# A change to a kernel

A Trainium2 kernel in Tile. Each change is traced through the code before it is run; then its result is given, and at the end why.

## The reference

~~~python
import jax, jax.numpy as jnp
from jax import lax
import numpy as np
D_MODEL = 1024
BATCH = 1
SEQ = 1024
DEPTH = 1
DEC_BATCH = 8
DEC_SEQ = 1
PAST_LEN = 8192
PAGE_SIZE = 128
D_A = D_MODEL
CHUNK = 128
N_GROUPS_A = D_A // CHUNK
GD_A = D_A // N_GROUPS_A
D_B = D_MODEL
POOL_WINDOWS = (2, 4, 8, 16)
N_GROUPS_B = len(POOL_WINDOWS)
GD_B = D_B // N_GROUPS_B
POOL_BUF = max(POOL_WINDOWS) - 1
PLE_DIM = 256
EPS = 1e-6
SPLITS = (D_A, 2 * D_A, 3 * D_A, 3 * D_A + D_B, 3 * D_A + 2 * D_B, 3 * D_A + 2 * D_B + D_MODEL)
D_IN = 3 * D_A + 2 * D_B + 2 * D_MODEL
kernel_name = "gated_chunk_gmlp_pool_hybrid_step"
def _rmsnorm(x, g):
    x32 = x.astype(jnp.float32)
    r = x32 * lax.rsqrt(jnp.mean(x32 * x32, axis=-1, keepdims=True) + EPS)
    return (r * g.astype(jnp.float32)).astype(x.dtype)
def _layernorm(x, g, b):
    x32 = x.astype(jnp.float32)
    mu = jnp.mean(x32, axis=-1, keepdims=True)
    xc = x32 - mu
    r = xc * lax.rsqrt(jnp.mean(xc * xc, axis=-1, keepdims=True) + EPS)
    return (r * g.astype(jnp.float32) + b.astype(jnp.float32)).astype(x.dtype)
def _chunk_spatial_mix(vn, w_s, b_s):
    bn, L, _ = vn.shape
    pad = (-L) % CHUNK
    vp = jnp.pad(vn, ((0, 0), (0, pad), (0, 0)))
    nc = (L + pad) // CHUNK
    vp = vp.reshape(bn, nc, CHUNK, N_GROUPS_A, GD_A)
    w = jnp.tril(w_s)
    s = jnp.einsum('hts,bcshd->bcthd', w, vp) + jnp.transpose(b_s)[None, None, :, :, None]
    return s.reshape(bn, nc * CHUNK, D_A)[:, :L]
def _pool_branch(xb, prev, pos0, w_lin, scale):
    bn, L, _ = xb.shape
    ext = jnp.concatenate([prev, xb], axis=1)
    e32 = ext.astype(jnp.float32)
    cs = jnp.concatenate([jnp.zeros_like(e32[:, :1]), jnp.cumsum(e32, axis=1)], axis=1)
    pos = pos0 + jnp.arange(L, dtype=jnp.int32)
    x32 = xb.astype(jnp.float32)
    outs = []
    for g, w in enumerate(POOL_WINDOWS):
        sl = slice(g * GD_B, (g + 1) * GD_B)
        win_sum = (cs[:, POOL_BUF + 1:POOL_BUF + 1 + L, sl]
                   - cs[:, POOL_BUF + 1 - w:POOL_BUF + 1 - w + L, sl])
        cnt = jnp.minimum(pos + 1, w).astype(jnp.float32)[None, :, None]
        outs.append(win_sum / cnt - x32[..., sl])
    pooled = jnp.stack(outs, axis=2).astype(xb.dtype)
    mixed = jnp.einsum('blgc,gcd->blgd', pooled, w_lin).reshape(bn, L, D_B) * scale
    return mixed, ext[:, -POOL_BUF:]
def _layer(h, p, prev_pool, pos0, pre_g, w_in, ln_g, ln_b, w_s, b_s, w_pool, pool_scale,
           w_pa, w_pb, w_out, post_g, w_ple, w_pg, ple_in_g, ple_out_g):
    L = h.shape[1]
    xn = _rmsnorm(h, pre_g)
    proj = jnp.einsum('bld,de->ble', xn, w_in)
    u, v, z_a, x_b, z_b, g_a, g_b = jnp.split(proj, SPLITS, axis=-1)
    u = jax.nn.gelu(u)
    vn = _layernorm(jax.nn.gelu(v), ln_g, ln_b)
    y_a = u * _chunk_spatial_mix(vn, w_s, b_s) * jax.nn.silu(z_a)
    pooled, new_pool = _pool_branch(x_b, prev_pool, pos0, w_pool, pool_scale)
    y_b = pooled * jax.nn.silu(z_b)
    m = (jax.nn.sigmoid(g_a) * jnp.einsum('ble,ed->bld', y_a, w_pa)
         + jax.nn.sigmoid(g_b) * jnp.einsum('ble,ed->bld', y_b, w_pb))
    h = h + _rmsnorm(jnp.einsum('bld,de->ble', m, w_out), post_g)
    e = jnp.einsum('blp,pd->bld', p, w_ple)
    gate = jax.nn.sigmoid(jnp.einsum('bld,de->ble', _rmsnorm(h, ple_in_g), w_pg))
    h = h + _rmsnorm(gate * e, ple_out_g)
    start = ((L - 1) // CHUNK) * CHUNK
    return h, vn[:, start:], new_pool
def setup_inputs(seed: int = 0) -> dict:
    key = jax.random.key(seed)
    ks = jax.random.split(key, 32)
    f32 = jnp.float32
    nrm = lambda k, shape, s: jax.random.normal(k, shape, f32) * s
    return {
        "x_prompt": nrm(ks[0], (BATCH, SEQ, D_MODEL), 1.0),
        "x_sample": nrm(ks[1], (DEC_BATCH, DEC_SEQ, D_MODEL), 1.0),
        "state_pool": nrm(ks[2], (DEPTH, DEC_BATCH, POOL_BUF, D_B), 1.0),
        "p_prompt": nrm(ks[3], (DEPTH, BATCH, SEQ, PLE_DIM), 1.0),
        "p_sample": nrm(ks[4], (DEPTH, DEC_BATCH, DEC_SEQ, PLE_DIM), 1.0),
        "pre_g": 1.0 + nrm(ks[5], (DEPTH, D_MODEL), 0.02),
        "w_in": nrm(ks[6], (DEPTH, D_MODEL, D_IN), D_MODEL ** -0.5),
        "ln_g": 1.0 + nrm(ks[7], (DEPTH, D_A), 0.02),
        "ln_b": nrm(ks[8], (DEPTH, D_A), 0.02),
        "w_s": nrm(ks[9], (DEPTH, N_GROUPS_A, CHUNK, CHUNK), CHUNK ** -0.5),
        "b_s": 1.0 + nrm(ks[10], (DEPTH, N_GROUPS_A, CHUNK), 0.02),
        "w_pool": nrm(ks[11], (DEPTH, N_GROUPS_B, GD_B, GD_B), GD_B ** -0.5),
        "pool_scale": 1.0 + nrm(ks[12], (DEPTH, D_B), 0.02),
        "w_pa": nrm(ks[13], (DEPTH, D_A, D_MODEL), D_A ** -0.5),
        "w_pb": nrm(ks[14], (DEPTH, D_B, D_MODEL), D_B ** -0.5),
        "w_out": nrm(ks[15], (DEPTH, D_MODEL, D_MODEL), D_MODEL ** -0.5),
        "post_g": 1.0 + nrm(ks[16], (DEPTH, D_MODEL), 0.02),
        "w_ple": nrm(ks[17], (DEPTH, PLE_DIM, D_MODEL), PLE_DIM ** -0.5),
        "w_pg": nrm(ks[18], (DEPTH, D_MODEL, D_MODEL), D_MODEL ** -0.5),
        "ple_in_g": 1.0 + nrm(ks[19], (DEPTH, D_MODEL), 0.02),
        "ple_out_g": 1.0 + nrm(ks[20], (DEPTH, D_MODEL), 0.02),
    }
def reference(x_prompt, x_sample, state_pool, p_prompt, p_sample, pre_g, w_in, ln_g, ln_b,
              w_s, b_s, w_pool, pool_scale, w_pa, w_pb, w_out, post_g, w_ple, w_pg,
              ple_in_g, ple_out_g):
    hp, hs = x_prompt, x_sample
    pv_list, pp_list, sv_list, sp_list = [], [], [], []
    for i in range(DEPTH):
        lw = (pre_g[i], w_in[i], ln_g[i], ln_b[i], w_s[i], b_s[i], w_pool[i], pool_scale[i],
              w_pa[i], w_pb[i], w_out[i], post_g[i], w_ple[i], w_pg[i], ple_in_g[i], ple_out_g[i])
        zero_prev = jnp.zeros((hp.shape[0], POOL_BUF, D_B), hp.dtype)
        hp, pv, pp = _layer(hp, p_prompt[i], zero_prev, 0, *lw)
        hs, sv, sp = _layer(hs, p_sample[i], state_pool[i], PAST_LEN, *lw)
        pv_list.append(pv); pp_list.append(pp); sv_list.append(sv); sp_list.append(sp)
    prompt_chunk_v = jnp.stack(pv_list)
    prompt_pool = jnp.stack(pp_list)
    sample_chunk_v = jnp.stack(sv_list)
    sample_pool = jnp.stack(sp_list)
    return (hp, hs, prompt_chunk_v, prompt_pool, sample_chunk_v, sample_pool)
_drawn_inputs = setup_inputs
def setup_inputs(seed=0):
    import zlib
    import numpy as np
    out = dict(_drawn_inputs(seed))
    spreads = {}
    factors = {'ln_g': 8.01,
     'ln_b': 8.462,
     'b_s': 33.898,
     'pool_scale': 23.579,
     'post_g': 13.128,
     'ple_in_g': 29.597,
     'ple_out_g': 19.795}
    for name, (base, spread) in spreads.items():
        noise = np.random.default_rng([zlib.crc32(name.encode()), seed]).standard_normal(out[name].shape)
        drawn = base * np.exp(spread * noise) if base else spread * noise
        out[name] = __import__('jax').numpy.asarray(drawn.astype(out[name].dtype))
    for name, factor in factors.items():
        out[name] = (out[name] * factor).astype(out[name].dtype)
    return out
~~~

## The kernel

This version passes the check below. Parts that the changes do not touch are left out, as marked.

~~~python
from contextlib import ExitStack
import concourse.bass as bass
import concourse.tile as tile
from concourse import mybir
from concourse._compat import with_exitstack
from concourse.masks import make_identity
F32 = mybir.dt.float32
F32R = mybir.dt.float32r
BF16 = mybir.dt.bfloat16
AF = mybir.ActivationFunctionType
ALU = mybir.AluOpType
P = 128
D = 1024
NB = D // P
SEQ = 1024
NS = 8
T = SEQ + NS
HALF = 512
QUART = 256
WIDE = T - HALF
QT = WIDE // 2
EPS = 1e-6
POOL_BUF = 15
FAST = (1, 1, 0, 1)
# ... lines 25 to 31 stand in the diff
SCRIPT = (('r', 0), ('n',), ('r', 1), ('p',), ('y',), ('r', 2), ('r', 3), ('x', 0), ('x', 1), ('b',), ('t',), ('r', 4), ('e', 2, 0), ('r', 5), ('e', 2, 1), ('e', 3, 0), ('m',), ('e', 3, 1), ('s',), ('r', 6))
MERGED = ((0, 'P1'), (1, 'P1'), (0, 'P2'), (1, 'P2'), (2, 'P1'), (2, 'P2'), (0, 'P7'), (0, 'P6'), (1, 'P7'), (1, 'P6'), (0, 'P5'), (0, 'P3'), (1, 'P5'), (1, 'P3'), (2, 'P7'), (2, 'P6'), (0, 'P4'), (1, 'P4'), (2, 'P5'), (2, 'P3'), (2, 'P4'))
LOADS = (('s',), ('w', 1), ('x', 4), ('x', 5), ('x', 6), ('x', 7), ('p',), ('q',))
HASTE = 8.0
# ... lines 36 to 41 left out
SLOTS = 46
AHEAD = 3
U0, V0, ZA0, XB0, ZB0, GA0, GB0 = (i * D for i in range(7))
class Op:
    def __init__(self, engine, seq, at, fixed):
        self.engine, self.seq, self.at, self.fixed = engine, seq, at, fixed
        self.calls, self.spent, self.busy, self.moved, self.table = [], [], 0.0, 0.0, 0
        self.before, self.after, self.names, self.fresh = set(), [], set(), set()
        self.late, self.ready, self.waits, self.patience = None, 0.0, 0, Planner.PATIENCE
        self.push = 0.0
class View:
    STEPS = ("rearrange", "bitcast", "unsqueeze", "to_broadcast")
    def __init__(self, name, model, steps=()):
        self.name, self.model, self.steps = name, model, steps
# ... lines 56 to 68 left out
        for step in self.steps:
# ... lines 70 to 72 left out
    def __init__(self, planner, engine):
        self.planner, self.engine = planner, engine
    def __getattr__(self, method):
        return lambda *args, **kwargs: self.planner.take(self.engine, method, args, kwargs)
class Planner:
    ENGINES = ("tensor", "vector", "scalar", "gpsimd", "sync")
# ... lines 79 to 82 left out
    def __init__(self, nc, slots, queues):
        self.nc, self.slots, self.queues = nc, slots, queues
        self.ops, self.seen, self.users, self.tags = [], {}, {}, {}
        self.makers, self.made, self.place = {}, {}, {}
        self.fixed, self.open, self.clock, self.patience = True, None, 0.0, self.PATIENCE
        self.push = 0.0
        for e in self.ENGINES:
            setattr(self, e, Taker(self, e))
# ... lines 91 to 93 left out
    def slot(self, name, model, make):
        self.tags[name], self.makers[name] = "slot", make
        return View(name, model)
# ... lines 97 to 110 left out
        row, parts = dims[0]
        first, start = divmod(start, row)
# ... lines 113 to 122 left out
    def run(ap):
        n = 1
        for s, m in reversed(list(ap.ap)[0 if bass.MemoryType.DRAM in str(ap.space) else 1 :]):
            if m == 1:
                continue
            if s != n:
                break
            n *= m
        return min(n * 4e-3, 4.0)
# ... lines 132 to 162 left out
            quick = quick and self.tags.get(reads[0].tensor.name) in (None, "slot")
# ... lines 164 to 200 left out
    def apart(self):
        self.open = None
    def wanted(self):
# ... lines 204 to 214 left out
        for op in self.ops:
            op.waits = len(op.before)
# ... lines 217 to 228 left out
        ready = {e: [] for e in self.ENGINES}
# ... lines 230 to 330 left out
):
    nc = tc.nc
    cpool = ctx.enter_context(tc.tile_pool(name="consts", bufs=1))
    spool = ctx.enter_context(tc.tile_pool(name="slots", bufs=1))
    small = ctx.enter_context(tc.tile_pool(name="small", bufs=20))
    dram = ctx.enter_context(tc.tile_pool(name="spill", bufs=1, space=bass.MemoryType.DRAM))
    accp = ctx.enter_context(tc.tile_pool(name="accp", bufs=1, space=bass.MemoryType.PSUM))
    bankp = ctx.enter_context(tc.tile_pool(name="bankp", bufs=2, space=bass.MemoryType.PSUM))
    plan = Planner(nc, SLOTS, {"bank": 2})
# ... lines 340 to 344 left out
    def slot(name, shape=(P, T), dt=F32):
        n_name[0] += 1
        name, n = f"{name}_{n_name[0]}", 1
        for d in shape[1:]:
            n *= d
        model = big.rearrange("p b t -> p (b t)")[:, :n].bitcast(dt)
        if len(shape) > 2:
            dims = "abc"[: len(shape) - 1]
            model = model.rearrange(f"p ({' '.join(dims)}) -> p {' '.join(dims)}", **dict(zip(dims, shape[1:])))
        return plan.slot(name, model, lambda i: spool.tile(list(shape), dt, tag=f"slot{i}", name=name, bufs=1))
    def sm(name):
        n_name[0] += 1
        return small.tile([P, 1], F32, tag="sm", name=f"{name}_{n_name[0]}")
    def banks(i):
        return one if i == 2 else [acc[i][:, q] for q in range(2)]
    def bank(name):
        n_name[0] += 1
        return plan.tile(bankp.tile([P, 512], F32, tag="bank", name=f"{name}_{n_name[0]}"), "bank")
    acc = [plan.tile(accp.tile([P, 2, 512], F32, tag=f"acc{i}", name=f"acc{i}"), "acc") for i in range(2)]
    one = [plan.tile(accp.tile([P, 512], F32, tag=f"one{i}", name=f"one{i}"), "acc") for i in range(2)]
# ... lines 365 to 369 left out
    def split(src, hi, lo):
        nc.scalar.activation(out=hi, in_=src, func=AF.Copy)
        nc.vector.tensor_tensor(out=lo, in0=src, in1=f32(hi), op=ALU.subtract)
    def dma(out, in_, by=None):
        (by or nc.sync).dma_start(out=out, in_=in_)
    def add(out, a, b):
        nc.vector.tensor_tensor(out=out, in0=a, in1=b, op=ALU.add)
    def sub(out, a, b):
        nc.vector.tensor_tensor(out=out, in0=a, in1=b, op=ALU.subtract)
# ... lines 379 to 387 left out
    none = cpool.tile([P, NS], F32, tag="none", name="none")
    nc.gpsimd.memset(none, 0.0)
    nc = plan
# ... lines 391 to 397 stand in the diff
            nc.vector.tensor_scalar(out=so_far[:n], in0=parts[-1][:n],
                                    scalar1=EPS if len(parts) == 1 else parts[0][:n], scalar2=None, op0=ALU.add)
            parts[:] = [so_far]
        parts.append(part)
    def rstd(parts, n=P, r=None):
        t, r = sm("ms"), sm("rstd") if r is None else r
        nc.vector.tensor_scalar(out=t[:n], in0=parts[-1][:n], scalar1=EPS if len(parts) == 1 else parts[0][:n],
                                scalar2=None, op0=ALU.add)
        nc.gpsimd.tensor_tensor(out=r[:n], in0=t[:n], in1=mhalf[:n], op=ALU.pow)
        return r
    def square_sum(src, n=P, bias=0.0, scratch=None):
# ... lines 409 to 416 left out
    def quarter(kp, j):
        both = big[:, 2 * kp : 2 * kp + 2, :].rearrange("p a t -> p (a t)")
        return (both[:, 2 * HALF :] if j else both[:, : 2 * HALF]).rearrange("p (k t) -> p k t", k=2)
    class Operand:
        QUARTERS = {"B11": (0, 0), "B12": (0, 1), "B21": (1, 0), "B22": (1, 1),
                    "T1": (0, 1), "T2": (0, 1), "T3": (0, 0), "T4": (1, 0)}
        def __init__(self, name, wide=WIDE):
            self.name, self.wide, self.parts = name, wide, {}
# ... lines 425 to 448 left out
        def at(self, what, k):
            return [part[:, k % 2, :] for part in self.parts[what, k // 2]]
    class Stored(Operand):
        ROWS = {"B11": ("b", 0, 0), "B21": ("b", 1, 0), "B22": ("b", 1, 1), "T2": ("low", 0, 0),
                "T1": ("low", 0, 1), "T4": ("high", 0, 0), "T3": ("high", 0, 1)}
        def __init__(self, name, b, low, high, wide=WIDE, free=None):
            super().__init__(name, wide)
            self.src, self.raw, self.free = {"b": b, "low": low, "high": high}, {}, free or {}
        def load(self, what):
            key, i, j = self.ROWS[what]
            first = self.wide if key == "low" else HALF
            c = slice(first, first + self.wide) if j else slice(0, first)
            for kk in range(2):
                r = (4 * i + 2 * kk) * P
                w = c.stop - c.start
                if what in self.free:
                    raw = self.free[what][:, kk * 2 * w : (kk + 1) * 2 * w].rearrange("p (k t) -> p k t", k=2)
                else:
                    raw = slot(f"{self.name}{what}", (P, 2, w))
                self.raw[what, kk] = raw
                dma(raw, self.src[key][r : r + 2 * P, c].rearrange("(k p) t -> p k t", p=P))
        def cut(self, what):
            for kk in range(2):
                split(self.raw.pop((what, kk)), *self.new(what, kk))
    def sums_of(lo, hi):
        a, b, c, d = lo[:, :HALF], lo[:, HALF:], hi[:, :HALF], hi[:, HALF:]
        sub(d, d, b)
# ... lines 476 to 490 stand in the diff
            return self.kept
        def prepare(self, what):
            w = slot(f"{self.name}w", (P, 2, 4, P), F32R)
# ... lines 494 to 499 stand in the diff
                sub(s1[:, 1], s1[:, 0], self.quarter(0, 0))
                sub(s4[:, 0], self.quarter(0, 1), s1[:, 1])
                split(s1[:, 1], hi, lo)
            elif what == "S3":
                s3 = self.sums()[1][:, 1]
                sub(s3, self.quarter(0, 0), self.quarter(1, 0))
                split(s3, hi, lo)
            else:
                split(self.sums()[0 if what == "S1" else 1][:, 0], hi, lo)
            self.ready[what] = hi, lo
    class Features:
        new = staticmethod(lambda wide: turn("wide", acc) if wide else turn("one", one))
        sums = (P, 2, WIDE)
        tail = True
        @staticmethod
        def view(ps, wide):
            return ps[:, :, :QT] if wide else ps
# ... lines 517 to 521 left out
        like = staticmethod(lambda t: t.rearrange("p (q t) -> p q t", q=2))
        cut = (slice(0, QT), slice(QT, HALF))
        bank = staticmethod(lambda ps, q: ps[:, q])
        @staticmethod
        def places():
            n = turn("pair", (0, 1))
            return one[n], one[1 - n], acc[0], acc[1]
    class Tokens:
        view = staticmethod(lambda ps, wide: ps)
        pieces = staticmethod(lambda ps, wide: [(ps, slice(0, HALF))])
        sums = (P, 2, HALF)
        tail = False
        like = staticmethod(lambda t: t)
        cut = (slice(0, HALF),)
        bank = staticmethod(lambda ps, q: ps)
        places = staticmethod(lambda: (acc[1][:, 0], one[1], one[0], acc[0][:, 0]))
# ... lines 538 to 541 left out
    class Turned(Weights):
        def __init__(self, pair, name):
            self.pair, self.name, self.ready, self.kept = pair, name, {}, None
        def fetch(self):
            pass
        def quarter(self, m, k):
            t = 2 * self.pair + m
            return big[:, 4 * k : 4 * k + 4, t * P : (t + 1) * P]
    def product(form, ps, weights, operand, what, first, last, again=False):
        plan.apart()
        wide = what not in ("B11", "B21", "T4")
        (wh, wl), early = weights, plan.clock < EARLY
        terms = [(k, i) for k in range(4) for i in range(3)]
        if early:
            terms = [(k, i) for kk in (0, 2) for ii in ((0, 1), (2,)) for k in (kk, kk + 1) for i in ii]
        for n, (k, i) in enumerate(terms):
            if early and n in (4, 6, 10):
                plan.apart()
            xh, xl = operand.at(what, k)
            w, x = ((wh, xh), (wl, xh), (wh, xl))[i] if early else ((wh, xh), (wh, xl), (wl, xh))[i]
            for o, c in form.pieces(ps, wide):
                nc.tensor.matmul(o, w[:, k, :], x[:, c], start=first and n == 0, stop=last and n == 11,
                                 skip_group_check=again)
    def halves(t, j):
        return Features.like(t[:, HALF:]) if j else t[:, :HALF]
# ... lines 567 to 573 stand in the diff
        plan = (("P1", "A11", "B11", "r1"), ("P6", "S2", "T2", "r2"), ("P2", "A12", "B21", "r1"),
                ("P7", "S3", "T3", "r3"), ("P4", "A22", "T4", "r5"), ("P5", "S1", "T1", "r4"),
                ("P3", "S4", "B22", "r4"))
        place = {p: r for p, _, _, r in plan}
        def evacuate(p):
            ps = form.view(at[place[p]], p not in ("P1", "P2", "P4"))
            if p == "P1":
                both = slot("u", form.sums)
                at["u"], at["u7"] = both[:, 0], both[:, 1]
                nc.scalar.activation(out=at["u"][:, :HALF], in_=ps, func=AF.Copy)
# ... lines 584 to 609 left out
            def run(p=p, a=a, b=b, r=r):
                new = r not in at
                if new:
                    at[r] = form.new(r not in ("r1", "r5"))
                product(form, at[r], weights.ready[a], operand, b, new, True, not new)
            steps.append(Step(lambda a=a: weights.prepare(a), run, lambda p=p: evacuate(p)))
        steps[0].loads = lambda: (weights.fetch(), user.loads())
        steps[-1].after.append(user.finish)
        return steps
    def seeded(weights, operand, user, form=Features, last=False):
        steps, at, cut, like = [], {}, form.cut, form.like
        plan_of = (("P1", "A11", "B11"), ("P7", "S3", "T3"), ("P6", "S2", "T2"), ("P2", "A12", "B21"),
                   ("P5", "S1", "T1"), ("P4", "A22", "T4"), ("P3", "S4", "B22"))
        part = lambda ps, q, c: form.bank(ps, q)[:, : c.stop - c.start]
# ... lines 624 to 645 left out
        for p, a, b in plan_of:
            def run(p=p, a=a, b=b):
                if p == "P1":
                    at.update(zip(("r1", "r4", "r2", "r3"), form.places()))
                r = {"P1": "r1", "P2": "r1", "P4": "r4", "P7": "r3"}.get(p, "r2")
                new = p in ("P1", "P7")
                if last and p == "P3":
                    for c in (slice(0, QUART), slice(QUART, HALF)):
                        product(columns(c), at[r], weights.ready[a], operand, b, False, True, True)
                        user.direct(0, 1, at[r][:, c], slice(HALF + c.start, HALF + c.stop))
# ... lines 656 to 665 stand in the diff
            self.pair, self.key, self.out = pair, key, None
            self.todo = []
        def loads(self):
            pass
        def outs(self):
            if self.out is None:
                self.out = [slot(self.key) for _ in range(2)]
            return self.out
        def direct(self, m, j, ps):
            nc.scalar.activation(out=halves(self.outs()[m], j), in_=ps, func=self.func)
        def summed(self, m, j, ps, u, free=None):
            add(halves(self.outs()[m], j), ps, u)
            self.todo.append((m, j))
        def spans(self):
            todo, self.todo = self.todo, []
            for m in range(2):
# ... lines 682 to 691 stand in the diff
    def run_stream(steps, first):
        for s in range(first, len(steps)):
# ... lines 694 to 709 stand in the diff
                f()
    FETCH = 6
    fetched, prepared = [0], [0]
    class Moving:
        def __init__(self, src, nk, name):
            self.src, self.nk, self.name = src, nk, name
            self.raw, self.hi, self.lo = {}, {}, {}
        def fetch(self, n, by=None):
            for kk in range(self.nk // 2):
                r = self.raw[n, kk] = slot(f"{self.name}raw", (P, 2, HALF))
                dma(r, self.src[kk * 2 * P : (kk + 1) * 2 * P, n * HALF : (n + 1) * HALF]
                    .rearrange("(k p) m -> p k m", p=P), by)
        def cut(self, n, kks=None):
# ... lines 723 to 730 left out
        def at(self, n, k):
            return self.hi[n, k // 2][:, k % 2, :], self.lo[n, k // 2][:, k % 2, :]
# ... lines 733 to 753 left out
    def sample_turned(src, nk, gain=None):
        st = slot("sst", (P, nk, NS))
        ps = bank("psst").rearrange("p (k t) -> p k t", t=16)
# ... lines 757 to 765 left out
        rows, ps = {}, []
        def load(r):
            for k in (r, r + 1):
                t = rows[k] = slot(f"{key}row", (P, D))
                dma(t, src[k * P : (k + 1) * P, :])
        def run(r):
            if not ps:
                ps.append(bank("sps"))
            sample_round(ps[0], turned(), lambda k, j: rows[k][:, j * HALF : (j + 1) * HALF], r)
            if r == NB - 2:
                finish(ps[0])
# ... lines 777 to 813 left out
        ps = bank("pxe").rearrange("p (k t) -> p k t", k=NB)
# ... lines 815 to 819 left out
    def pushed(key, do, *args):
        plan.push = PUSH[key]
        do(*args)
        plan.push = 0.0
    S = NB
    xop = Operand("x")
    inp = lambda c0, i: w_in[:, c0 + 2 * i * P : c0 + (2 * i + 2) * P]
    NPAIR = NB // 2
# ... lines 828 to 832 left out
        ps = bank("vt")
# ... lines 834 to 858 left out
        nm, part = sm("nmean"), sm("npart")
# ... lines 860 to 901 left out
        ps = bank("lncol")
# ... lines 903 to 936 left out
    def sample_spatial():
        ps = bank("smix").rearrange("p (h t) -> p h t", h=NB)
# ... lines 939 to 941 left out
        first = lnt["bs"].rearrange("p (h t) -> p h t", h=NB)[:, :, :1]
        add(smix_s, smix_s, first.to_broadcast([P, NB, NS]))
    kept = {}
    for key in ("ga", "gb", "ya", "yb"):
        kept[key] = dram.tile([D, T], F32, tag=key, name=key)
    for key, w in (("ya", WIDE), ("yb", WIDE), ("wo", HALF), ("wg", HALF)):
        kept[key + "low"] = dram.tile([HALF, 2 * w], F32, tag=key + "low", name=key + "low")
        kept[key + "high"] = dram.tile([HALF, HALF + w], F32, tag=key + "high", name=key + "high")
    kept["h"] = dram.tile([T, D], F32, tag="h", name="h")
    kept["mix"] = dram.tile([D, SEQ], F32, tag="mix", name="mix")
    kept["e"] = dram.tile([T, D], F32, tag="e", name="e")
    hscales, scales = cpool.tile([P, NB], F32, tag="hscales", name="hscales"), {}
# ... lines 954 to 961 stand in the diff
        sums_of(lo, hi)
        if w == HALF:
            spill(key + "low", b, lo)
        else:
            r = kept[key + "low"][b * P : (b + 1) * P, :]
# ... lines 967 to 970 left out
    def stored(key, src, width, free=None):
        return Stored(key, src, kept[key + "low"], kept[key + "high"], width, free)
    class Gate(User):
        func = AF.Sigmoid
        def done(self):
            for m in range(2):
                spill(self.key, 2 * self.pair + m, self.out[m])
    us = {}
    class U(User):
        func = AF.Gelu_apprx_tanh
        def done(self):
            us[self.pair] = self.out
    class ZA(User):
        func = AF.Silu
        def done(self):
            u = us.pop(self.pair)
# ... lines 987 to 993 stand in the diff
                                               in1=lnt["off"][:, b].unsqueeze(1).to_broadcast([P, NB, P]),
                                               op0=ALU.mult, op1=ALU.add)
                mul(zt, zt, mixed)
                mul(z[:, SEQ:], z[:, SEQ:], smix_s[:, b, :])
        def store(self):
# ... lines 999 to 1005 stand in the diff
    masks = {}
    def pool_state():
        dma(state_sb[: NS * POOL_BUF], state.rearrange("b r d -> (b r) d"))
    def small_tables():
        for g, w in enumerate(WINDOWS):
            m = masks[g] = small.tile([P, NS], F32, tag="mask", name=f"mask{g}", bufs=NPAIR)
            nc.gpsimd.memset(m, 1.0)
            nc.gpsimd.affine_select(out=m, in_=m, pattern=[[-POOL_BUF, NS]], compare_op=ALU.is_ge,
# ... lines 1014 to 1020 stand in the diff
        ps = bank("state").rearrange("p (b t) -> p b t", b=NB)
        for b in range(NB):
            nc.tensor.matmul(ps[:, b, :NS], state_sb[:n, b * P : (b + 1) * P], masks[b // 2][:n, :],
                             start=True, stop=True)
        nc.vector.tensor_copy(past, ps[:, :, :NS])
    class XB(User):
        def tails(self):
            ps = bank("tail")
            b = 2 * self.pair
# ... lines 1030 to 1061 left out
    def mixes(g):
        steps, held = [], {}
        def loads():
            held["raw"] = slot("wpool", (P, 2, 2 * P))
            dma(held["raw"], w_pool[g].rearrange("(k p) m -> p k m", p=P))
        def prepare():
            w = slot("wpoolw", (P, 2, 2, 2 * P), F32R)
            split(held["raw"], w[:, 0], w[:, 1])
            held["w"] = w
        for m in range(2):
# ... lines 1072 to 1083 left out
            def evacuate(m=m):
                z = zbs[g][m]
                for j in range(2):
                    nc.vector.scalar_tensor_tensor(out=halves(z, j), in0=Features.view(held[m, j], j == 1),
                                                   scalar=col(1, 2 * g + m), in1=halves(z, j),
                                                   op0=ALU.mult, op1=ALU.mult)
            steps.append(Step(nothing if m else prepare, run, evacuate))
        steps[0].loads = loads
        return steps
    class Merge(User):
        def loads(self):
            self.out = [reload(self.key, 2 * self.pair + m, self.key) for m in range(2)]
        def row(self, m, j):
            return halves(big[:, 2 * self.pair + m, :], j)
        def direct(self, m, j, ps):
            mul(self.row(m, j), ps, halves(self.out[m], j))
        def summed(self, m, j, ps, u, free=None):
            free = ps if free is None else free
            add(free, ps, u)
            self.direct(m, j, free)
    class MergeB(Merge):
        def direct(self, m, j, ps):
# ... lines 1106 to 1113 stand in the diff
    vsteps, vusers = [], []
    for i, (w, u) in enumerate(pairs_of(V0, V, "v")):
# ... lines 1116 to 1131 stand in the diff
    merged = lambda src, i: src[:, 2 * i * P : (2 * i + 2) * P]
    pausers = [Merge(i, "ga") for i in range(NPAIR)]
    pasteps = [seeded(Weights(merged(w_pa, i), "pa"), yaop, u)
               for i, u in enumerate(pausers)]
    pbusers = [MergeB(i, "gb") for i in range(NPAIR)]
    pbsteps = [seeded(Weights(merged(w_pb, i), "pb"), ybop, u)
               for i, u in enumerate(pbusers)]
    every = lambda groups: [s for g in groups for p in g for s in p]
    steps = [vsteps[i][EDGE.index(p)] for i, p in MERGED]
    steps += [s for p in vsteps[EDGES:] + gasteps for s in p] + every(usteps)
    late = []
    for g, (x, z, mix) in enumerate(bsteps):
        steps += x[:LATE] + late + x[LATE:] + z
# ... lines 1145 to 1152 stand in the diff
    flow = [s for p in gasteps for s in p] + [s for p in usteps[0] for s in p]
    for n, t in enumerate([NB - 1, *range(NB - 1)]):
        s = 5 + 4 * n
        at(flow[s - 2], lambda t=t: v_fetch(t))
        at(flow[s], lambda t=t: ln_stats(t))
        at(flow[s], lambda t=t: ln_apply(t))
        at(flow[s + 1], lambda t=t: v_split(t))
        at(flow[s + 5], lambda t=t: spatial(t))
    at(flow[4], lambda: ln_stats(S, NS))
    at(flow[5], lambda: ln_apply(S, NS))
    at(flow[6], sample_spatial)
# ... lines 1164 to 1170 stand in the diff
        at(bsteps[g][1][4], u.tails)
        for i in range(2):
            at(bsteps[g][1][1 + 2 * i], lambda u=u, i=i: u.window(i))
        def store(g=g):
            for m in range(2):
                spill("yb", 2 * g + m, zbs[g][m])
            if g >= 2:
                yblow[g] = [reload("yb", 2 * (g - 2) + m, "yblow") for m in range(2)]
        at(bsteps[g][2][1], store)
        if g >= 2:
            then = bsteps[g + 1][1] if g + 1 < NPAIR else gbsteps[1]
# ... lines 1182 to 1187 left out
    def turn_over(op, loads, cuts, parts=PARTS):
        for what, l, c in zip(parts, loads, cuts):
# ... lines 1190 to 1218 left out
    half = lambda j: slice(j * HALF, (j + 1) * HALF)
    h_of, parts, hn_of, samples = {}, {}, {}, {}
# ... lines 1221 to 1223 left out
        def loads(self):
            pass
# ... lines 1226 to 1230 left out
        def direct(self, m, j, ps):
            t = self.tile(m)
            gather(parts[t], square_sum(ps))
            nc.scalar.activation(out=h_of[t][:, half(j)], in_=ps, func=AF.Copy)
        def summed(self, m, j, ps, u, free=None):
            t = self.tile(m)
            o = h_of[t][:, half(j)]
            add(o, ps, u)
            gather(parts[t], square_sum(o))
        def finish(self):
            pass
# ... lines 1242 to 1258 left out
        parts[t] = []
# ... lines 1260 to 1266 left out
        b, src = slot("hblocks", (P, D)), kept["h"][t * P : (t + 1) * P, :]
# ... lines 1268 to 1273 left out
        plan.patience = HASTE
        for t in ts:
            do(t)
        plan.patience = plan.PATIENCE
# ... lines 1278 to 1315 left out
        def direct(self, m, j, ps, c=None):
            gated(2 * self.pair + m, c or half(j), ps)
            if m:
                gate_finish(2 * self.pair + m)
        def summed(self, m, j, ps, u, free=None):
            t = 2 * self.pair + m
            o = ge[t][:, half(j)]
            add(o, ps, u)
            gated(t, half(j), o)
        def finish(self):
            for m in range(2):
                if 2 * self.pair + m in ge:
                    gate_finish(2 * self.pair + m)
# ... lines 1329 to 1340 left out
    for step in outsteps[0][2:]:
        step.soonest = whole
# ... lines 1343 to 1363 left out
    we = Moving(w_ple, 2, "we")
# ... lines 1365 to 1370 left out
        src = p_prompt[h * HALF : (h + 1) * HALF].rearrange("(p t) c -> p t c", t=4)
# ... lines 1372 to 1384 left out
        raw = we.raw[n, 0]
# ... lines 1386 to 1388 left out
        we.hi[n, 0], we.lo[n, 0] = hi, lo
# ... lines 1390 to 1393 left out
        ps = banks(e_ps[q, n])
# ... lines 1395 to 1405 left out
        ps = e_ps.pop((q, n))
# ... lines 1407 to 1415 left out
        e, ps, turned = slot("es", (P, D)), bank("sps"), sample_turned(praw[2], 2)
# ... lines 1417 to 1422 left out
        raw = we.raw[0, 0] = slot("weraw", (P, 2, HALF))
# ... lines 1424 to 1437 left out
        get = {"s": lambda: dma(xe[:NS], x_sample), "x": x_load, "p": lambda: p_load(1),
               "q": lambda: dma(psl[:NS], p_sample), "w": lambda s: steps[s].loads()}
# ... lines 1440 to 1446 left out
        fetched[0] = HEAD + AHEAD
        early_loads()
        plan.fixed = False
        ps = bank("warm")
# ... lines 1451 to 1521 left out
def kernel(**inputs):
# ... lines 1523 to 1529 left out
    for name in _INS:
        a = _np.ascontiguousarray(inputs[name])
        arrays[f"in_{name}_dram"] = a
        args.append(nc.dram_tensor(f"in_{name}_dram", a.shape, _mybir.dt.from_np(a.dtype), kind="ExternalInput").ap())
    for i, (shape, dtype) in enumerate(_OUTS):
        dt = _mybir.dt.from_np(_np.dtype(dtype))
        args.append(nc.dram_tensor(f"out_{i}_dram", shape, dt, kind="ExternalOutput").ap())
# ... lines 1537 to 1540 left out
~~~

## The check

Each version is built for the chip and then run in the instruction-level simulator with its race detector on. The run must end, and the outputs must be finite and agree with the reference within bounds. A version can fail by a data race, a semaphore race, a deadlock, NaN or inf, wrong values, a read of memory that it has not written, or a refusal by the build. The simulator fills memory that was never written with NaN and refuses most reads of bytes that still belong to an earlier tile. Tile gives a tile its slot at its first write; tiles of one tag take their slots in the order in which the code first writes them, while other ready work may be reordered; a deadlock over slots is found when the kernel is built.

## Change 1, to the kernel above

~~~diff
--- before.py
+++ after.py
@@ -25,7 +25,7 @@
 SIDES = (0, 1, 0, 0, 0, 1, 0, 0)
 EARLY = 40.0
 WE = 1
-PUSH = {'hs': -4.0, 'norm': -5.0, 'half': 0.0, 'cut': -1.0, 'e': 2.0, 'we': -2.0, 'vw': -9.0, 'p': 3.0, 'out': 1.0}
+PUSH = {'hs': -4.0, 'norm': -5.0, 'half': 0.0, 'cut': -1.0, 'e': 2.0, 'we': -2.0, 'vw': -9.0, 'p': 3.0, 'out': 3.0, 'tok': 1.0}
 WARM = 9
 EDGES = 3
 HEAD = 7
@@ -391,7 +391,10 @@
     junk = cpool.tile([P, HALF], BF16, tag="junk", name="junk")
     big = cpool.tile([P, NB, T], F32, tag="big", name="big")
     flat = big.rearrange("p b t -> p (b t)")
-    KEPT = 8 * WIDE
+    KEPT = 4 * D
+    def room(i):
+        first = i * D if i < 4 else KEPT + (i - 4) * D
+        return flat[:, first : first + D]
     def gather(parts, part, n=P):
         if parts:
             so_far = sm("sofar")
@@ -476,15 +479,24 @@
         sub(b[:, :HALF], b[:, :HALF], a)
         add(a, d[:, :HALF], a)
         sub(c, c, a)
+    rooms = [(0, 1), (2, 3)]
     class Weights:
-        def __init__(self, src, name):
-            self.src, self.name, self.ready, self.kept = src, name, {}, None
+        mine = None
+        def __init__(self, src, name, rooms=None, kept=None):
+            self.src, self.name, self.ready, self.rooms, self.mine = src, name, {}, rooms, None
+            self.kept = kept and [room(i).rearrange("p (a k m) -> p a k m", a=2, m=P) for i in kept]
         def fetch(self):
-            self.raw = [slot(f"{self.name}raw", (P, 4, 2 * P)) for _ in range(2)]
+            self.mine = self.rooms and rooms.pop(0)
+            self.raw = [room(i).rearrange("p (k m) -> p k m", k=4) for i in self.mine] if self.mine else [
+                slot(f"{self.name}raw", (P, 4, 2 * P)) for _ in range(2)]
             for i, r in enumerate(self.raw):
                 dma(r, self.src[i * HALF : (i + 1) * HALF].rearrange("(k p) m -> p k m", p=P))
         def quarter(self, m, k):
             return self.raw[k][:, :, m * P : (m + 1) * P]
+        def leave(self):
+            if self.mine:
+                rooms.append(self.mine)
+                self.mine = None
         def sums(self):
             if not self.kept:
                 self.kept = [slot(f"{self.name}s", (P, 2, 4, P)) for _ in range(2)]
@@ -494,6 +506,8 @@
             hi, lo = w[:, 0], w[:, 1]
             if what[0] == "A":
                 split(self.quarter(int(what[1]) - 1, int(what[2]) - 1), hi, lo)
+                if what == "A22":
+                    self.leave()
             elif what == "S2":
                 s1, s4 = self.sums()
                 add(s1[:, 0], self.quarter(1, 0), self.quarter(1, 1))
@@ -567,7 +581,7 @@
     class Step:
         def __init__(self, prepare, run, evacuate, loads=None):
             self.prepare, self.run, self.evacuate, self.loads = prepare, run, evacuate, loads
-            self.before, self.after, self.soonest = [], [], 0
+            self.before, self.after, self.soonest, self.room = [], [], 0, False
     nothing = lambda: None
     def strassen(weights, operand, user, form=Features, order=None):
         steps, at = [], {}
@@ -656,10 +670,131 @@
                     return
                 product(Tokens if r in ("r1", "r4") else form, at[r], weights.ready[a], operand, b,
                         new, True, not new)
-            steps.append(Step(lambda a=a: weights.prepare(a), run, lambda p=p: pushed("out", evacuate, p)))
-        steps[0].loads = lambda: (weights.fetch(), user.loads())
+            steps.append(Step(lambda a=a: weights.prepare(a), run, lambda p=p: pushed("out" if form.tail else "tok", evacuate, p)))
+        steps[0].loads, steps[0].room = lambda: (weights.fetch(), user.loads()), getattr(weights, "rooms", False)
         steps[-1].after.append(user.finish)
         return steps
+    class Second:
+        PLACES = {"B11": (0, 0), "B12": (0, 1), "B21": (1, 0), "B22": (1, 1),
+                  "T1": (0, 1), "T2": (1, 1), "T3": (0, 0), "T4": (1, 0)}
+        def __init__(self, operand, what):
+            self.operand, self.what, self.parts = operand, what, {}
+            i, j = operand.QUARTERS[what]
+            self.raw = [quarter(2 * i + kk, j)[:, :, :HALF] for kk in range(2)]
+        def prepare(self, kk=None):
+            if kk is None:
+                (b11, b12), (b21, b22) = ([r[:, :, :QUART], r[:, :, QUART:]] for r in self.raw)
+                sub(b12, b12, b11)
+                sub(b22, b22, b12)
+                sub(b11, b22, b11)
+                sub(b21, b21, b22)
+                return
+            self.parts[kk] = [slot(f"second{c}", (P, 2, HALF), F32R) for c in "hl"]
+            split(self.raw[kk], *self.parts[kk])
+        def at(self, what, k):
+            kk, j = self.PLACES[what]
+            parts = self.parts[kk] if what[0] == "T" else self.operand.parts[self.what, kk]
+            return [p[:, k, j * QUART : (j + 1) * QUART] for p in parts]
+    def duet(a, b, second):
+        sides, ats, banked, w = (a, b), ({}, {}), {}, {}
+        plan_of = (("P1", "A11", "B11", "r1"), ("P7", "S3", "T3", "r3"), ("P6", "S2", "T2", "r2"),
+                   ("P2", "A12", "B21", "r1"), ("P5", "S1", "T1", "r2"), ("P3", "S4", "B22", "r2"))
+        like, view, cuts = Features.like, lambda ps: Features.view(ps, True), Features.cut
+        def evacuate(n, p):
+            at, user = ats[n], sides[n][1]
+            one, two = at["r1"], at["r2"]
+            if p == "P1":
+                for q, c in enumerate(cuts):
+                    nc.scalar.activation(out=two[:, q, : c.stop - c.start], in_=one[:, c], func=AF.Copy)
+                nc.scalar.activation(out=two[:, 1, HALF - QT : QT], in_=none, func=AF.Copy)
+            elif p == "P7":
+                at["w"] = slot("w", (P, WIDE))
+                nc.scalar.activation(out=like(at["w"]), in_=view(at["r3"]), func=AF.Copy)
+            elif p == "P6":
+                if not n:
+                    banked["t"] = flat[:, KEPT + 3 * D + 2 * NS : KEPT + 4 * D + 2 * NS].rearrange("p (n t) -> p n t", n=2)
+                for q, c in enumerate(cuts):
+                    add(banked["t"][:, n, c], two[:, q, : c.stop - c.start], at["w"][:, c])
+            elif p == "P2":
+                user.direct(0, 0, one)
+            elif p == "P5":
+                user.summed(1, 1, view(two), like(at["w"]), like(at["w"]))
+            else:
+                user.direct(0, 1, view(two))
+        def main(n):
+            for p, key, what, r in plan_of:
+                def run(n=n, p=p, key=key, what=what, r=r):
+                    if p == "P1":
+                        ats[n].update(zip(("r1", "r4", "r2", "r3"), Features.places()))
+                    new = p in ("P1", "P7")
+                    product(Tokens if r == "r1" else Features, ats[n][r], sides[n][0].ready[key],
+                            second.operand, what, new, True, not new)
+                yield Step(lambda n=n, key=key: sides[n][0].prepare(key), run,
+                           lambda n=n, p=p: pushed("out", evacuate, n, p))
+        def weights():
+            first, then = (side[0].quarter(1, 1) for side in sides)
+            (x11, x12), (x21, x22) = ([x[:, 2 * k : 2 * k + 2] for k in range(2)] for x in (first, then))
+            def part(name, src, keys):
+                n = src.shape[1]
+                t = slot(name, (P, 2, n, P), F32R)
+                split(src, t[:, 0], t[:, 1])
+                for i, key in enumerate(keys):
+                    w[key] = [t[:, c, 2 * i : 2 * i + 2] for c in range(2)]
+            part("qx", first, ("A11", "A12"))
+            part("qy", x22, ("A22",))
+            add(x22, x21, x22)
+            sub(x21, x11, x21)
+            sub(x11, x22, x11)
+            sub(x12, x12, x11)
+            part("qs", then, ("S3", "S1"))
+            part("qs", first, ("S2", "S4"))
+            for side in sides:
+                side[0].leave()
+        small = {"P1": ("A11", "B11", 2), "P7": ("S3", "T3", 3), "P6": ("S2", "T2", 2), "P2": ("A12", "B21", 1),
+                 "P5": ("S1", "T1", 2), "P4": ("A22", "T4", 3), "P3": ("S4", "B22", 2)}
+        def sub_run(p):
+            key, what, r = small[p]
+            new = p in ("P1", "P7")
+            if new:
+                banked[r] = bank("q")[:, :QUART]
+                banked[1] = ats[0]["r1"][:, :QUART]
+            plan.apart()
+            wh, wl = w[key]
+            terms = [(k, a, x) for k in range(2) for xh, xl in [second.at(what, k)]
+                     for a, x in ((wh, xh), (wh, xl), (wl, xh))]
+            for n, (k, a, x) in enumerate(terms):
+                nc.tensor.matmul(banked[r], a[:, k], x, start=new and n == 0, stop=n == 5, skip_group_check=not new)
+        def sub_out(p):
+            t = lambda n, j: banked["t"][:, n, j * QUART : (j + 1) * QUART]
+            ps = banked[small[p][2]]
+            if p == "P1":
+                nc.scalar.activation(out=banked[1], in_=ps, func=AF.Copy)
+            elif p == "P7":
+                add(t(1, 1), ps, t(1, 1))
+            elif p == "P6":
+                add(t(1, 0), ps, t(1, 0))
+            elif p == "P2":
+                a[1].part(1, 0, 0, ps, t(0, 0))
+            elif p == "P5":
+                b[1].part(1, 0, 1, ps, t(1, 1))
+            elif p == "P4":
+                b[1].part(1, 0, 0, ps, t(1, 0))
+            else:
+                a[1].part(1, 0, 1, ps, t(0, 1))
+        def group(ps, prepare=nothing):
+            def run():
+                for p in ps:
+                    sub_run(p)
+                    pushed("out", sub_out, p)
+            return Step(prepare, run, nothing)
+        x, y = list(main(0)), list(main(1))
+        x[0].loads = lambda: (a[0].fetch(), a[1].loads())
+        y[0].loads = lambda: (b[0].fetch(), b[1].loads())
+        x[0].room = y[0].room = True
+        ends = group(("P5", "P4")), group(("P3",))
+        ends[1].after += [b[1].shape, a[1].finish, b[1].finish]
+        return ([*x[:5], y[0], x[5]],
+                [*y[1:5], group(("P1", "P7"), weights), y[5], group(("P6", "P2"))], ends)
     class User:
         func = AF.Copy
         def __init__(self, pair, key="o"):
@@ -682,10 +817,17 @@
                 js = sorted(j for mm, j in todo if mm == m)
                 if js:
                     yield self.out[m], slice(HALF if js[0] else 0, T if js[-1] else HALF), m
-        def finish(self):
+        def part(self, m, j, n, ps, u):
+            c = slice(j * HALF + n * QUART, j * HALF + (n + 1) * QUART)
+            add(self.outs()[m][:, c], ps, u)
+            if (m, j) not in self.todo:
+                self.todo.append((m, j))
+        def shape(self):
             if self.func != AF.Copy:
                 for t, c, _ in self.spans():
                     nc.scalar.activation(out=t[:, c], in_=t[:, c], func=self.func)
+        def finish(self):
+            self.shape()
             self.done()
         def done(self):
             pass
@@ -694,16 +836,21 @@
             step = steps[s]
             for f in step.before:
                 f()
-            if s + FETCH < len(steps):
-                for t in range(fetched[0], s + FETCH + 1):
-                    if steps[t].loads:
-                        steps[t].loads()
-                fetched[0] = max(fetched[0], s + FETCH + 1)
+            def load():
+                while fetched[0] < min(len(steps), s + FETCH + 1):
+                    step = steps[fetched[0]]
+                    if step.room and not rooms:
+                        return
+                    if step.loads:
+                        step.loads()
+                    fetched[0] += 1
+            load()
             for t in range(prepared[0], min(len(steps), s + AHEAD + 1)):
                 if steps[t].soonest > s:
                     break
                 steps[t].prepare()
                 prepared[0] = t + 1
+            load()
             step.run()
             step.evacuate()
             for f in step.after:
@@ -954,8 +1101,8 @@
     kept["wg"] = dram.tile([D, D], F32, tag="wg", name="wg")
     def spill(key, b, src, by=None):
         (by or nc.sync).dma_start(out=kept[key][b * P : (b + 1) * P, :], in_=src)
-    def reload(key, b, name):
-        t = slot(name)
+    def reload(key, b, name=None, there=None):
+        t = slot(name) if there is None else there
         dma(t, kept[key][b * P : (b + 1) * P, :])
         return t
     def store_sums(key, b, lo, hi, w=WIDE):
@@ -987,7 +1134,7 @@
             for m, z in enumerate(self.out):
                 b = 2 * self.pair + m
                 mul(z, z, u[m])
-                mixed = slot("mixed", (P, SEQ))
+                mixed = flat[:, KEPT + 2 * T : KEPT + 2 * T + SEQ]
                 dma(mixed, kept["mix"][b * P : (b + 1) * P, :])
                 zt, mixed = (a.rearrange("p (t c) -> p t c", c=P) for a in (z[:, :SEQ], mixed))
                 nc.vector.scalar_tensor_tensor(out=mixed, in0=mixed, scalar=lncol[:, 0, b : b + 1],
@@ -999,7 +1146,8 @@
             for m, z in enumerate(self.out):
                 spill("ya", 2 * self.pair + m, z)
             if self.pair >= 2:
-                self.others = [reload("ya", 2 * (self.pair - 2) + m, "yalow") for m in range(2)]
+                self.others = [reload("ya", 2 * (self.pair - 2) + m, there=flat[:, KEPT + m * T : KEPT + (m + 1) * T])
+                               for m in range(2)]
         def sums(self, m):
             store_sums("ya", 2 * (self.pair - 2) + m, self.others[m], self.out[m])
     q_h, q_l, zbs, yblow = {}, {}, {}, {}
@@ -1014,7 +1162,7 @@
                                     fill=0.0, base=w - 1 - POOL_BUF, channel_multiplier=1)
             nc.gpsimd.affine_select(out=m, in_=m, pattern=[[POOL_BUF, NS]], compare_op=ALU.is_ge,
                                     fill=0.0, base=POOL_BUF - 1, channel_multiplier=-1)
-    state_sb, tail = flat[:, KEPT : KEPT + D], flat[:, KEPT + 2 * T : KEPT + 2 * T + D]
+    state_sb = tail = flat[:, KEPT + 2 * T : KEPT + 2 * T + D]
     past = cpool.tile([P, NB, NS], F32, tag="past", name="past")
     def state_sums():
         n = NS * POOL_BUF
@@ -1106,8 +1254,8 @@
             o, row = halves(self.out[m], j), self.row(m, j)
             mul(o, ps, o)
             add(row, row, o)
-    def pairs_of(c0, cls, key):
-        return [(Weights(inp(c0, i), key), cls(i, key)) for i in range(NPAIR)]
+    def pairs_of(c0, cls, key, kept=()):
+        return [(Weights(inp(c0, i), key, c0 != V0, (4, 5) if i in kept else None), cls(i, key)) for i in range(NPAIR)]
     def at(step, f):
         step.after.append(f)
     EDGE = ("P1", "P2", "P7", "P6", "P5", "P3", "P4")
@@ -1116,16 +1264,23 @@
         vsteps.append(strassen(w, xop, u, order=EDGE) if i < EDGES else seeded(w, xop, u))
         vusers.append(u)
     gasteps = [seeded(w, xop, u) for w, u in pairs_of(GA0, Gate, "ga")]
+    second, ends = Second(xop, "T4"), {}
+    def duo(a, b):
+        *lists, then = duet(a, b, second)
+        ends[id(lists[1][-1])] = then
+        return lists
     usteps = []
     zausers = []
-    for (w, u), (wz, z) in zip(pairs_of(U0, U, "u"), pairs_of(ZA0, ZA, "za")):
-        usteps.append((seeded(w, xop, u), seeded(wz, xop, z)))
-        zausers.append(z)
+    for n, (u, z) in enumerate(zip(pairs_of(U0, U, "u", ()), pairs_of(ZA0, ZA, "za", ()))):
+        usteps.append(duo(u, z) if n in (0, 1, 2, 3) else [seeded(*side) for side in ((u[0], xop, u[1]), (z[0], xop, z[1]))])
+        zausers.append(z[1])
     bsteps, xusers = [], []
     for g, ((w, u), (wz, z)) in enumerate(zip(pairs_of(XB0, XB, "xb"), pairs_of(ZB0, ZB, "zb"))):
         bsteps.append((seeded(w, xop, u), seeded(wz, xop, z), mixes(g)))
         xusers.append(u)
-    gbsteps = [seeded(w, xop, u) for w, u in pairs_of(GB0, Gate, "gb")]
+    gb = pairs_of(GB0, Gate, "gb", (2, 3))
+    gbsteps = [seeded(w, xop, u) for w, u in gb]
+    gbsteps[1:3] = duo(*gb[1:3])
     c = [T + 4 * w for w in (0, HALF, HALF + WIDE, HALF + 2 * WIDE)]
     through = {what: flat[:, c[i] : c[i + 1]] for i, what in enumerate(("T4", "T1", "B22"))}
     yaop, ybop = stored("ya", kept["ya"], WIDE, through), stored("yb", kept["yb"], WIDE)
@@ -1145,8 +1300,14 @@
         late = mix
     steps += gbsteps[0][:LATE] + late + gbsteps[0][LATE:]
     steps += [s for p in gbsteps[1:] + pasteps + pbsteps for s in p]
+    for i in range(len(steps) - 1, -1, -1):
+        for n, step in enumerate(ends.get(id(steps[i]), ())):
+            steps.insert(i + 2 + 2 * n, step)
     at(vsteps[0][0], ln_loads)
     at(vsteps[1][4], spatial_weights)
+    at(vsteps[3][0], second.prepare)
+    for kk in range(2):
+        at(vsteps[3][2 + 2 * kk], lambda kk=kk: second.prepare(kk))
     for i, u in enumerate(vusers):
         at(steps[steps.index(vsteps[i][-1]) + 3], lambda u=u, i=i: v_sample(u.out, i))
     at(vsteps[3][0], ln_rows)
@@ -1164,7 +1325,7 @@
     at(flow[8], spatial_offsets)
     uflow = every(usteps) + bsteps[0][0] + bsteps[0][1]
     for i, z in enumerate(zausers):
-        at(uflow[14 * (i + 1) + 1], z.store)
+        at(uflow[14 * (i + 1) + 2], z.store)
     at(bsteps[0][0][2], pool_state)
     at(bsteps[0][0][4], state_sums)
     for g, u in enumerate(xusers):
~~~

### Trace

1. Hunks in order.
- `PUSH`: 'out' becomes 3.0, 'tok' is added; scheduling priority only.
- `KEPT` goes from 8*WIDE to 4*D; `room(i)` gives 1024-float pieces of `flat`.
- `Weights` can load into rooms of `big`, keep sums in rooms, and `leave`.
- `A22` prepare calls `leave`.
- `Step` gains `room`; `seeded` passes it and picks the 'tok' key.
- `Second` splits xop's T4 quarter once more.
- `duet` interleaves two seeded products, sharing a nested P4; it uses `one`, `acc`, tag "bank" and `flat`.
- `User.part`, `shape`, `finish` change.
- `run_stream` gets a `load` that stalls on empty `rooms`.
- `reload` takes `there`; `mixed` and `others` move into `flat`, and `state_sb` moves within it.
- `pairs_of`, `usteps`, `gbsteps` and `ends` wire it in; `store` moves one step later.

2. Layout of `big`: 8*1032 = 8256 floats. Rooms 0..3 cover 0..4096. `others` cover 4096..6160, `mixed`, `state_sb` and `tail` 6160..7184, `banked["t"]` 7184..8208. All lie within 8256. Kept rooms 4 and 5 cover 4096..6144. These do not overlap except where they share in time: kept rooms are given only to gb pairs 2 and 3, after the U/ZA stage that uses `others`.

3. Do rooms overwrite the data that `Second` reads? Its raw is `quarter(2*1+kk, 0)`: rows 4-5 and 6-7, floats 4128..5152 and 6192..7216. Rooms end at 4096. The first room fetch, ga0 at step index 28, comes at s = 22, which is past the 21 MERGED steps. No overlap.

4. Is the algebra of `Second.prepare` right? b12 = B12-B11 (T1), b22 = B22-T1 (T2), b11 = T2-B11 = B22-B12 (T3), b21 = B21-T2 (T4). `sums_of` gives the same sign, `sub(c, c, a)`. PLACES agree: T1 (0,1), T2 (1,1), T3 (0,0), T4 (1,0). The B parts come from xop.parts["T4", kk], whose lifetime is in left-out lines. The formulas hold.

5. Can `load` leave a step prepared before it is fetched? Take a duet at positions 0..13. Both rooms are held; `weights` is the prepare of position 11 and runs at s = 8. Position 14 wants its fetch at s = 8: the first `load()` returns on empty `rooms`, the prepare then calls `leave` twice, and the second `load()` fetches it. Its own prepare comes at s = 11. In seeded runs the room goes back at start+2 and is wanted again later. The stall is short and the fetch always precedes the prepare.

6. `ends`: with i the index of the second list's last step, inserts go to i+2 and i+4. So the order is next[0], ends0, next[1], ends1, next[2]. `ends1.after` runs `b[1].shape`, `a[1].finish` (us filled), `b[1].finish` (us popped). `store` at `uflow[14*(i+1)+2]` is next[2], after that. For i = 3 it is `uflow[58]`, which exists. The order is sound.

7. Tag "bank" has 2 buffers, and `sub_run` takes both for P1 and P7. The last `spatial` sits at flow[38], and the first group is flow[39] (28 + 11). The visible bank requests of the pooling stage, such as `state_sums` at `bsteps[0][0][4]`, follow ends1. No slot cycle appears from the printed lines.

8. Nested start flags: `banked[1]` is `ats[0]["r1"][:, :QUART]`, seeded by an ACT copy, then matmul P2 with start False. The Trainium skill's PSUM page says engine writes leave `has_written` alone; x's P1 and P2 had set those bits over columns 0..255, so P2 adds. This place holds, provided that bank is not restarted in between; y's r1 is the other `one`.

9. The PSUM places of the two sides. `places` reads `n = turn("pair", (0, 1))` and `return one[n], one[1 - n], acc[0], acc[1]`, zipped to ("r1", "r4", "r2", "r3"). Only `one` alternates. With n = 0 for x: r1 = one[0], r2 = acc[0], r3 = acc[1]. For y, n = 1: r1 = one[1], r2 = acc[0], r3 = acc[1]. Thus both sides name the same acc[0] as r2. Question: is x finished with acc[0] when y first writes it?

10. Code order is `[*x[:5], y[0], x[5]]` with main's sequence P1, P7, P6, P2, P5, P3. By hand:
- x P1: `two` (acc[0]) = xP1.
- x P7: acc[1] is drained to `w`.
- x P6: adds into acc[0] = xP1+xP6; copied with w to `banked["t"][:,0]`.
- x P2: drained from one[0].
- x P5: acc[0] = xP1+xP6+xP5; `summed(1, 1)` reads it.
- y[0]: run puts yP1 in one[1]; its `evacuate(1, "P1")` executes `nc.scalar.activation(out=two[:, q, : c.stop - c.start], in_=one[:, c], func=AF.Copy)` with two = ats[1]["r2"] = acc[0].
- x[5]: P3 with `new = p in ("P1", "P7")` False, so start False, onto acc[0].

11. Could y's evacuation come later than x[5]? `run_stream` calls `step.run()` and then `step.evacuate()` before the next s, so the copy is recorded before x's P3 matmuls. The accesses name the same `acc` tile, so dependency tracking keeps that order: copy, then P3. No race arises; the order itself is the wrong one.

12. Consequence: the copy replaces xP1+xP6+xP5 on both 260-column halves (252 columns plus 8 zeros on the second). x P3 adds to yP1, the `has_written` bits still being set by x's earlier matmuls. `direct(0, 1, view(two))` hands yP1+xP3 to side x in place of xP1+xP6+xP5+xP3. Then y P6 adds to yP1+xP3, so y's U2, its C22, its C12 and `banked["t"][:,1]` all carry a stray xP3. This repeats in all four U/ZA duets and in the gb duet. The values are finite and of ordinary magnitude.

13. Could the intended result survive, with C12 not needing the old sum? Seeded Winograd has C12 = P1+P6+P5+P3, and `evacuate` for P3 adds nothing else. The lost sum is needed.

14. Remaining places: the `through` ranges 1032..7240 overlap rooms, kept rooms and the first floats of `banked["t"]`; the moment of those loads is in left-out lines, so no finding. `mixed` is reused per m, ordered by overlap. Operand legality: ACT and VectorE touch PSUM with one PSUM input each in the new adds; fp32 outputs.

15. Weighing: the acc[0] overwrite is fixed by program order, so it happens on every schedule, and nothing seen stops the build or the run before outputs are compared. u, z_a and gate g_b enter y_a and m, hence the hidden outputs, by full-size errors. The forecast is finite wrong values.

Verdict before the run: it gives wrong values (chance of passing: 6 in 100).

### Result

The version gave wrong values.

~~~text
output 0 (1, 1024, 1024): relative error 8.213e-01 (under 2e-2 is asked for); farthest at (0, 883, 904): 140.40386962890625 for 1.3727771043777466
output 1 (8, 1, 1024): relative error 9.882e-01 (under 2e-2 is asked for); farthest at (6, 0, 559): 2.1184134483337402 for -117.19612884521484
output 2 (1, 1, 128, 1024): relative error 8.124e-07 (under 2e-2 is asked for); farthest at (0, 0, 23, 187): 53.427730560302734 for 53.42760467529297
output 3 (1, 1, 15, 1024): relative error 6.223e-07 (under 2e-2 is asked for); farthest at (0, 0, 4, 695): 3.1139674186706543 for 3.11397123336792
output 4 (1, 8, 1, 1024): relative error 7.679e-07 (under 2e-2 is asked for); farthest at (0, 7, 0, 333): 24.26169776916504 for 24.26165199279785
output 5 (1, 8, 15, 1024): relative error 1.474e-07 (under 2e-2 is asked for); farthest at (0, 2, 14, 861): -2.5207414627075195 for -2.5207386016845703
~~~

## Trying a fix

Steps 9 to 12 found it: the x and y sides share `acc[0]` as r2, and `y[0]` stands before `x[5]`. Outputs 0 and 1, off by 8.213e-01 and 9.882e-01, carry it; outputs 2 to 5 agree. A repair can finish x's P3 first.

~~~diff
--- before.py
+++ after.py
@@ -794,5 +794,5 @@
         ends = group(("P5", "P4")), group(("P3",))
         ends[1].after += [b[1].shape, a[1].finish, b[1].finish]
-        return ([*x[:5], y[0], x[5]],
+        return ([*x, y[0]],
                 [*y[1:5], group(("P1", "P7"), weights), y[5], group(("P6", "P2"))], ends)
     class User:
~~~

With `x[5]` first, P3 lands on xP1+xP6+xP5 and `direct(0, 1, view(two))` reads it before y's P1 copy seeds `acc[0]` again. Both lists keep seven steps, so `weights`, `ends`, `flow` and `uflow` keep their positions, and `places` still alternates. Only y's fetch and A11 prepare move one step later. The risk is a second fault hidden by the wrong values, such as the nested P4 or the `through` loads, whose lines are partly left out. Chance of passing: 88 in 100.

The patched version passed the check.

The run confirms that placing `x[5]` before `y[0]` removes the wrong values; the patched version was not run on a chip. It cures the fault and gives up having yP1's matmuls ahead of x's P3. Delaying only y's seeding copy would keep them there, since yP1 has its own `one` bank. "Only y's fetch and A11 prepare move one step later" is false: y's P1 run moves later too, and x's S4 prepare and P3 run move one step earlier.

## Why change 1 failed

The deciding rule is the code's program order over a shared tile: dependency tracking keeps the recorded order and does not ask whether it is the intended one. Before the change, U and ZA ran as whole `seeded` products in turn, so P3 had been read out before the next P1 copy. A chip would be harmed too: the order is legal and tracked, and the Trainium skill's PSUM page says ScalarE writes leave `has_written` unchanged. Chip behaviour: not run.

The trace in hindsight. The forecast was right, by the real cause. Step 9 found the shared tile; steps 10 and 11 decided the case by laying out the order of the steps and showing an ordered overwrite and not a race.

The failing run settles that no race, slot cycle, unwritten read or build refusal came first. The patched version keeps the rooms, the nested product and the `ends` order, so the doubts of steps 2 to 8 and 14 are closed for this check. Step 3's lifetime of the old quarters, step 4's `xop.parts`, step 9's `turn` and step 14's `through` loads rested on left-out lines. No second fault showed.

To carry over. When two accumulation sequences are interleaved, write down each accumulator's physical tile for both sides. Where both sides use one tile at the same place, check that neither side's seeding write, be it a copy or a starting matmul, lands before the other side's last accumulation there has been read out.
